# Two-layer encoder with latent and dilated attention and gated feed-forward

A Trainium2 kernel in Tile, and a series of changes to it. Each change is traced through the code, then its result is given.

The kernel runs two layers over a resident `[P, 2, D_MODEL]` activation tile `X`; each layer has latent-attention heads, dilated-attention heads, and a gated feed-forward with a three-tap convolution. `Weights` streams packed weights through four raw buffers and splits each unit into a rounded `hi` part on ScalarE and a remainder `lo` part on VectorE, so that three partial products per product recover the precision that one rounded product would lose. Attention is pipelined by `iteration`, which overlaps the scores of one head pair with the probability transposes and values of the previous one and with projection matmuls. The feed-forward loop issues `up(j)` and `gate(j)` for 22 column blocks and a delayed `down` for the first 18; the last four `down` blocks follow the loop. PSUM tiles come from the tags `S` (two slots), `A` and `O` (one each) and `acc` (four), and the framework derives every wait from tile accesses, while the `tc.manual_schedule` blocks take their engine order from the code.

## The inputs

The reference program's inputs, by name, type and shape:

~~~text
x: float32 [1, 256, 1024]
positions: int32 [1, 256]
rel_bias: float32 [32, 8]
attn_norm: float32 [2, 1024]
w_in: float32 [2, 1024, 2208]
g_cq: float32 [2, 384]
g_ckv: float32 [2, 256]
w_uq: float32 [2, 384, 768]
w_ukv: float32 [2, 256, 1024]
g_mla_q: float32 [2, 96]
g_mla_k: float32 [2, 96]
g_dil_q: float32 [2, 64]
g_dil_k: float32 [2, 64]
w_out: float32 [2, 1024, 1024]
ffn_norm: float32 [2, 1024]
w_up: float32 [2, 1024, 5632]
conv_w: float32 [2, 3, 5632]
conv_b: float32 [2, 5632]
w_down: float32 [2, 2816, 1024]
~~~

## The kernel

This version passes the check below. Parts that the changes do not touch are left out, as marked.

~~~python
import math
from contextlib import ExitStack
import numpy as np
import concourse.bass as bass
import concourse.tile as tile
from concourse import mybir
from concourse._compat import with_exitstack
F32 = mybir.dt.float32
F32R = mybir.dt.float32r
I32 = mybir.dt.int32
AF = mybir.ActivationFunctionType
ALU = mybir.AluOpType
AX = mybir.AxisListType
PSUM = bass.MemoryType.PSUM
DRAM = bass.MemoryType.DRAM
P = 128
LINE = 32
D_MODEL = 1024
SEQ = 256
DEPTH = 2
HEADS = 8
HD = 64
NOPE = 64
ROPE = 32
QK = NOPE + ROPE
Q_LORA = 384
KV_LORA = 256
D_FF = 2816
NF = D_FF // P
EPS = 1e-6
N_BUCKETS = 32
MAX_DIST = 1024
ROPE_THETA = 10000.0
PATTERNS = ((128, 1), (512, 4), (2048, 16))
W_BUFS = 6
W_SLACK = 1
LO_LAG = 1
RAW_BUFS = 4
RAW_COLS = 2048
FFN_LAG = 3
FFN_HOLD = 4
assert FFN_LAG <= FFN_HOLD
START = 5
COUNTS = [3, 4, 4, 4, 4, 4, 5, 4, 3]
SHARES = {2: (1, 1, 1), 3: (2, 1, 1), 4: (2, 2, 0), 5: (2, 3, 0)}
WARM = 8
FIRST = 5
OUT_ORDER = (0, 1, 2, 3, 4, 5, 6, 7)
CQ_KTS = ((0,), (1,), (2, 3), (4, 5), (6, 7))
O_CQ, O_CKV, O_Q, O_K, O_V = 0, 384, 672, 1184, 1696
def ffn_order():
    o = []
    for j in range(NF):
        o += [("gate", j), ("up", j)]
        if FFN_LAG <= j < NF + FFN_LAG - FFN_HOLD:
            o.append(("down", j - FFN_LAG))
    return o + [("down", j) for j in range(NF - FFN_HOLD, NF)]
FFN_AT = {u: i for i, u in enumerate(ffn_order())}
# ... lines 59 to 85 left out
PRM = {}
def _prm_layout():
    c = 0
    for l in range(DEPTH):
        for name, n in (("attn_norm", 8), ("ffn_norm", 8), ("g_cq", 3), ("g_ckv", 2),
                        ("conv_w", 3 * 44), ("conv_b", 44), ("g_dil_q", 1), ("g_dil_k", 1),
                        ("g_mla_q", 1), ("g_mla_k", 1), ("rope_q", 32), ("rope_k", 32)):
            PRM[name, l] = (c, c + n)
            c += n
    return c
N_PRM = _prm_layout()
# ... lines 97 to 111 left out
class Weights:
# ... lines 113 to 123 left out
    def gain(self, unit):
        name = {"uq": "g_cq", "ukv": "g_ckv"}.get(unit[1])
        if name is None:
            return None
        a = PRM[name, unit[0]][0] + unit[2][0]
        return self.prm[:, a:a + 1]
    def load(self):
# ... lines 131 to 134 left out
        r = self.raw_pool.tile([P, RAW_COLS], F32, name=f"raw{t}", tag="raw")
# ... lines 136 to 140 left out
    def split_hi(self):
        u = self.n_hi
        t, o, _ = self.where[u]
        n = self.units[u][-1]
        hi = self.w_pool.tile([P, 1024], F32R, name=f"wh{u}", tag="whi")
        g = self.gain(self.units[u])
        self.nc.scalar.activation(hi[:, :n], self.raw[t][:, o:o + n], AF.Copy, scale=1.0 if g is None else g)
        self.parts[u] = [hi]
        self.n_hi += 1
    def split_lo(self):
        u = self.n_lo
        t, o, last = self.where[u]
        n = self.units[u][-1]
        hi = self.parts[u][0]
        lo = self.w_pool.tile([P, 1024], F32R, name=f"wl{u}", tag="wlo")
        g = self.gain(self.units[u])
        raw, hi = self.raw[t][:, o:o + n], hi.bitcast(F32)[:, :n]
        if g is None:
            self.nc.vector.tensor_tensor(out=lo[:, :n], in0=raw, in1=hi, op=ALU.subtract)
        else:
            self.nc.vector.scalar_tensor_tensor(out=lo[:, :n], in0=raw, scalar=g, in1=hi,
                                                op0=ALU.mult, op1=ALU.subtract)
        self.parts[u].append(lo)
        self.n_lo += 1
        if last:
            del self.raw[t]
            self.load()
    def fill(self, most=1):
        limit = min(len(self.units), self.n_done + W_BUFS - W_SLACK)
        for _ in range(most):
            if self.n_hi < limit:
                self.split_hi()
            if self.n_lo < self.n_hi - LO_LAG:
                self.split_lo()
    def fill_hi(self):
        if self.n_hi < min(len(self.units), self.n_done + W_BUFS - W_SLACK):
            self.split_hi()
    def fill_lo(self):
        if self.n_lo < self.n_hi:
            self.split_lo()
    def get(self, u):
        while self.n_hi <= u:
            self.split_hi()
        while self.n_lo <= u:
            self.split_lo()
        return self.parts[u]
    def done(self, u):
        assert u == self.n_done
        del self.parts[u]
        self.n_done += 1
# ... lines 191 to 201 left out
def encoder(ctx: ExitStack, tc: tile.TileContext, wpk, x, prm, cst, oh, rb, pos, out):
    nc = tc.nc
    one = ctx.enter_context(tc.tile_pool(name="one", bufs=1))
    rawp = ctx.enter_context(tc.tile_pool(name="rawp", bufs=RAW_BUFS))
    wp = ctx.enter_context(tc.tile_pool(name="wp", bufs=W_BUFS))
    work = ctx.enter_context(tc.tile_pool(name="work", bufs=2))
    psa = ctx.enter_context(tc.tile_pool(name="psa", bufs=1, space=PSUM))
    dram = ctx.enter_context(tc.tile_pool(name="dram", bufs=1, space=DRAM))
    uid = [0]
    def nm(s):
        uid[0] += 1
        return f"{s}_{uid[0]}"
    def wide():
        return work.tile([P, 512], F32, name=nm("t2"), tag="t2", bufs=7)
    def mid():
        return work.tile([P, 256], F32, name=nm("t1"), tag="t1", bufs=9)
    def nat(n=512, tag="nat", bufs=3):
        return work.tile([P, 2, n], F32, name=nm(tag), tag=tag, bufs=bufs)
    def small(n, dt=F32):
        return work.tile([P, max(n, LINE)], dt, name=nm("s"), tag=f"s{n}_{dt}", bufs=8 if n <= 32 else 2)[:, :n]
    def few(n, tag, bufs=1):
        return work.tile([P, LINE], F32, name=nm(tag), tag=tag, bufs=bufs)[:, :n]
    def bank():
        return psa.tile([P, 512], F32, name=nm("S"), tag="S", bufs=2)
    def tbank():
        return psa.tile([P, 512], F32, name=nm("A"), tag="A", bufs=1)
    def obank():
        return psa.tile([P, 512], F32, name=nm("O"), tag="O", bufs=1)
    def acc():
        return psa.tile([P, 512], F32, name=nm("acc"), tag="acc", bufs=4)
    def tt(o, a, b, op):
        nc.vector.tensor_tensor(out=o, in0=a, in1=b, op=op)
    def ts(o, a, s1, op0, s2=None, op1=None):
        if op1 is None:
            nc.vector.tensor_scalar(out=o, in0=a, scalar1=s1, scalar2=None, op0=op0)
        else:
            nc.vector.tensor_scalar(out=o, in0=a, scalar1=s1, scalar2=s2, op0=op0, op1=op1)
    def stt(o, a, s, b, op0, op1):
        nc.vector.scalar_tensor_tensor(out=o, in0=a, scalar=s, in1=b, op0=op0, op1=op1)
    def act(o, a, f, **kw):
        nc.scalar.activation(o, a, f, **kw)
    def ptt(o, a, b, op):
        nc.gpsimd.tensor_tensor(out=o, in0=a, in1=b, op=op)
    def pts(o, a, s1, op0, s2=None, op1=None):
        if op1 is None:
            s2, op1 = (0.0, ALU.add) if op0 == ALU.mult else (1.0, ALU.mult)
        nc.gpsimd.tensor_scalar(out=o, in0=a, scalar1=s1, scalar2=s2, op0=op0, op1=op1)
    def pstt(o, a, s, b, op0, op1):
        t = small(a.free_size())
        t = t.rearrange("p (a b) -> p a b", b=a.shape[-1]) if len(a.shape) == 3 else t
        pts(t, a, s, op0)
        ptt(o, t, b, op1)
    mm = nc.tensor.matmul
    def rsqrt(o, v, n, neg=False, pool=False):
        mul, fma = (ptt, pstt) if pool else (tt, stt)
        i1, y = small(n, I32), small(n, I32)
        ts(i1, v.bitcast(I32), 1, ALU.logical_shift_right)
        ts(y, i1, -1.0, ALU.mult, float(0x5F3759DF), ALU.add)
        y = y.bitcast(F32)
        for it in range(3):
            a, b = small(n), small(n)
            mul(a, y, y, ALU.mult)
            last = it == 2
            flip = neg and last
            fma(b, a, 0.5 if flip else -0.5, v, ALU.mult, ALU.mult)
            z = o if last else small(n)
            fma(z, b, -1.5 if flip else 1.5, y, ALU.add, ALU.mult)
            y = z
    X = one.tile([P, 2, D_MODEL], F32, name="X")
    cst_s = one.tile([P, 160], F32, name="cst_s")[:, :152]
    prm_s = one.tile([P, -(-N_PRM // LINE) * LINE], F32, name="prm_s")[:, :N_PRM]
    W = Weights(nc, wpk, rawp, wp, prm_s)
    oh_s = wide()[:N_BUCKETS + 1]
    rb_s = one.tile([N_BUCKETS + 1, P], F32, name="rb_s")
    pos_s = one.tile([P, LINE], I32, name="pos_s")[:, :2]
    ones = one.tile([P, P], F32, name="ones")
    nc.vector.memset(ones, 1.0)
    warm = obank()
    for _ in range(WARM):
        nc.tensor.matmul(warm[:, :P], ones, ones, start=True, stop=True)
    def load_x(q, t, c):
        q.dma_start(X[:, t, 512 * c:512 * c + 512], x[t * P:t * P + P, 512 * c:512 * c + 512])
    nc.scalar.dma_start(cst_s, cst)
    load_x(nc.sync, 0, 0)
    load_x(nc.scalar, 1, 0)
    W.load()
    W.load()
    load_x(nc.sync, 0, 1)
    load_x(nc.sync, 1, 1)
    W.load()
    W.load()
    nc.sync.dma_start(pos_s, pos)
# ... lines 294 to 298 left out
    def par(name, l):
        a, b = PRM[name, l]
        return prm_s[:, a:b]
    R = P // HEADS
    scr = dram.tile([HEADS, R, 512], F32, name="scr")
    Bn = one.tile([P, HEADS, 384], F32, name="Bn")
    def bias_tables():
        pt = bank()
        mm(pt, rb_s, oh_s, start=True, stop=True)
        t = wide()
        act(t, pt, AF.Copy)
        nc.sync.dma_start(scr.rearrange("h r x -> (h r) x"), t)
        for g in range(P // R):
            nc.sync.dma_start(Bn[g * R:(g + 1) * R, :, :], bass.AP(
                tensor=scr.tensor, offset=scr.offset + 127 - g * R, ap=[[511, R], [R * 512, HEADS], [1, 384]]))
    cosg = one.tile([P, DEPTH, 2, 2, 32], F32, name="cosg")
    sing = one.tile([P, DEPTH, 2, 2, 32], F32, name="sing")
# ... lines 316 to 337 left out
    def rope_tables(rc, rh):
        sn, sh, cs = small(32), small(32), small(32)
        for o, a in ((sn, rc), (sh, rh)):
            tc.keep_in_program_order(nc.scalar.activation(o, a, AF.Sin))
        s2 = small(32)
        ptt(s2, sh, sh, ALU.mult)
        pts(cs, s2, -2.0, ALU.mult, 1.0, ALU.add)
        c3v = cs.rearrange("p (t f) -> p t f", t=2)
        s3v = sn.rearrange("p (t f) -> p t f", t=2)
        for l in range(DEPTH):
            for i, name in enumerate(("rope_q", "rope_k")):
                g = par(name, l)
                for half in range(2):
                    gb = g[:, 16 * half:16 * half + 16].unsqueeze(1).to_broadcast([P, 2, 16])
                    sl = slice(16 * half, 16 * half + 16)
                    ptt(cosg[:, l, i, :, sl], c3v, gb, ALU.mult)
                    if half:
                        pstt(sing[:, l, i, :, sl], s3v, -1.0, gb, ALU.mult, ALU.mult)
                    else:
                        ptt(sing[:, l, i, :, sl], s3v, gb, ALU.mult)
    gqk = one.tile([P, LINE], F32, name="gqk")[:, :DEPTH * 2].rearrange("p (l g) -> p l g", l=DEPTH)
    def gain_products():
        for l in range(DEPTH):
            ptt(gqk[:, l, 0:1], par("g_mla_q", l), par("g_mla_k", l), ALU.mult)
            ptt(gqk[:, l, 1:2], par("g_dil_q", l), par("g_dil_k", l), ALU.mult)
    def turn(src, nk, pt):
        for i in range(nk):
            nc.tensor.transpose(pt[:, i * P:(i + 1) * P], src[:, i * P:(i + 1) * P], ident)
        return pt
    def keep_T(pt, nk, gain, hi, lo, k0, tok):
        sl = slice(tok * P, tok * P + P)
        pv = pt[:, :nk * P].rearrange("p (k t) -> p k t", k=nk)
        if gain is not None:
            tv = wide()[:, :nk * P].rearrange("p (k t) -> p k t", k=nk)
            tt(tv, pv, gain.unsqueeze(2).to_broadcast([P, nk, P]), ALU.mult)
            pv = tv
        act(hi[:, k0:k0 + nk, sl], pv, AF.Copy)
        tt(lo[:, k0:k0 + nk, sl], pv, hi.bitcast(F32)[:, k0:k0 + nk, sl], ALU.subtract)
    def split_T(src, nk, gain, hi, lo, k0, tok, pt=None):
        keep_T(turn(src, nk, bank() if pt is None else pt), nk, gain, hi, lo, k0, tok)
    class State:
        pass
    def new_xT():
        s = State()
        s.both = work.tile([P, 2, 8, SEQ], F32R, name=nm("xhl"), tag="xhl", bufs=1)
        s.hi, s.lo = s.both[:, 0], s.both[:, 1]
        s.ss = small(4)
        return s
    def xT_turn(tok, c, pt=None):
        return turn(X[:, tok, 512 * c:512 * c + 512], 4, bank() if pt is None else pt)
    def xT_keep(s, gain, tok, c, pt):
        keep_T(pt, 4, gain[:, 4 * c:4 * c + 4], s.hi, s.lo, 4 * c, tok)
    def xT_square(s, tok, c):
        act(wide(), X[:, tok, 512 * c:512 * c + 512], AF.Square, accum_out=s.ss[:, 2 * c + tok:2 * c + tok + 1])
    def xT_part(s, gain, tok, c, pt=None):
        xT_keep(s, gain, tok, c, xT_turn(tok, c, pt))
        xT_square(s, tok, c)
    def xT_stats(s):
        t = small(2)
        ptt(t, s.ss[:, 0:2], s.ss[:, 2:4], ALU.add)
        s.ms = few(2, "ms", 2)
        s.e1 = few(2, "e1", 2)
        s.r = few(2, "r", 2)
        pts(s.ms, t, 1.0 / D_MODEL, ALU.mult, EPS, ALU.add)
        pts(s.e1, s.ms, EPS, ALU.mult)
        rsqrt(s.r, s.ms, 2)
    def group(units, kts, lhs, accs, width, off=0, toks_outer=False, drop=True, ktot=8, fill=True):
        steps = []
        def one_step(u, ks, tok):
            hi, lo = W.get(u)
            sl = slice(tok * P, tok * P + P)
            for i, k in enumerate(ks):
                rh = hi[:, i * width[0] + off:i * width[0] + off + width[1]]
                rl = lo[:, i * width[0] + off:i * width[0] + off + width[1]]
                o = accs[tok][:, :width[1]]
                mm(o, lhs.hi[:, k, sl], rh, start=k == 0, stop=False)
                mm(o, lhs.lo[:, k, sl], rh, start=False, stop=False)
                mm(o, lhs.hi[:, k, sl], rl, start=False, stop=k == ktot - 1)
        if toks_outer:
            order = [(u, t) for t in range(2) for u in range(len(units))]
        else:
            order = [(u, t) for u in range(len(units)) for t in range(2)]
        for u, t in order:
            def step(u=u, t=t):
                one_step(units[u], kts[u], t)
                if drop and t == 1:
                    W.done(units[u])
                if fill:
                    W.fill()
            steps.append(step)
        return steps
    def run(steps):
        for s in steps:
            s()
    class Heads:
        def __init__(self, l, mla, q, k, v, pairs, fq=None):
            self.fq = fq
            self.mla, self.qn, self.kn, self.v, self.pairs = mla, q, k, v, pairs
            self.gain = gqk[:, l, 0:1] if mla else gqk[:, l, 1:2]
            self.st = [State() for _ in range(HEADS)]
        def turns(self, i):
            return (i, i + 1) if self.mla else (i,)
        def turn_qk(self, i):
            pt = tbank()
            n = QK if self.mla else 2 * HD
            for o, src in ((0, self.qn), (SEQ, self.kn)):
                for t in range(2):
                    x = src[:, t, i, :] if self.mla else src[:, t, i * HD:(i + 2) * HD]
                    nc.tensor.transpose(pt[:n, o + t * P:o + t * P + P], x, ident)
            self.pt = pt
# ... lines 448 to 458 left out
        def scores(self, i):
            pair = self.st[i:i + 2]
            for s in pair:
                s.ps = bank()
            order = [(s, t) for t in range(2) for s in pair]
            if self.mla:
                order = [(s, t) for s in pair for t in range(2)]
            for s, t in order:
                mm(s.ps[:, t * SEQ:(t + 1) * SEQ], s.qk[0][:, t * P:t * P + P], s.qk[1], start=True, stop=True)
# ... lines 468 to 485 left out
        def exponents(self, i):
            s = self.st[i]
            src, mn, f = s.exp
            for t in range(2):
                act(s.p[:, t * SEQ:(t + 1) * SEQ], src[:, t * SEQ:(t + 1) * SEQ], AF.Exp,
                    scale=f[:, t:t + 1] if self.mla else -1.0, bias=mn[:, t:t + 1], accum_out=s.den[:, t:t + 1])
        def normalise(self, i):
            s = self.st[i]
            rd = small(2)
            nc.vector.reciprocal(rd, s.den)
            for t in range(2):
                ts(s.p[:, t * SEQ:(t + 1) * SEQ], s.p[:, t * SEQ:(t + 1) * SEQ], rd[:, t:t + 1], ALU.mult)
        def turn_p(self, i):
            s = self.st[i]
            pt = (obank if i % 2 else tbank)()
            for k in range(2):
                for t in range(2):
                    nc.tensor.transpose(pt[:, k * SEQ + t * P:k * SEQ + t * P + P],
                                        s.p[:, t * SEQ + k * P:t * SEQ + k * P + P], ident)
            s.pt = wide()
            act(s.pt, pt, AF.Copy)
        def values(self, i):
            self.o = obank()
            for k in range(2):
                for e in range(2):
                    mm(self.o[e * HD:(e + 1) * HD, :SEQ], self.v[:, k, (i + e) * HD:(i + e + 1) * HD],
                       self.st[i + e].pt[:, k * SEQ:(k + 1) * SEQ], start=k == 0, stop=k == 1)
        def keep_o(self, i):
            m = State()
            m.hi = work.tile([P, 1, SEQ], F32R, name=nm("mh"), tag="mh", bufs=6)
            m.lo = work.tile([P, 1, SEQ], F32R, name=nm("ml"), tag="ml", bufs=6)
            act(m.hi[:, 0, :], self.o[:, :SEQ], AF.Copy)
            tt(m.lo[:, 0, :], self.o[:, :SEQ], m.hi.bitcast(F32)[:, 0, :], ALU.subtract)
            self.pairs[i // 2 + (0 if self.mla else 4)] = m
    def layer(l, sx, late, bias):
# ... lines 521 to 530 left out
            def __init__(self):
                self.a = None
            def __getitem__(self, t):
                if self.a is None:
                    self.a = [acc(), acc()]
                return self.a[t]
        qd, kd = nat(), nat()
        ssd = work.tile([P, 2, 2, HEADS], F32, name=nm("ssd"), tag="ssd", bufs=1)
        fd = work.tile([P, 2, 2 * HEADS], F32, name=nm("fd"), tag="fd", bufs=1)
        def head_scale(dst, f, t):
            return f[:, 8 * t:8 * t + 8].unsqueeze(2).to_broadcast([P, HEADS, dst.shape[-1]])
        def d_evac(i, dst, t, a):
            act(dst[:, t, :], a, AF.Copy)
            sq = wide()
            act(sq, a, AF.Square)
            return sq
        def d_sum(i, t, sq):
            nc.vector.tensor_reduce(out=ssd[:, i, t, :], in_=sq.rearrange("p (h d) -> p h d", h=HEADS),
                                    axis=AX.X, op=ALU.add)
# ... lines 550 to 561 left out
        def d_factor(i, dst, toks=range(2)):
            rsqrt(fd[:, i, :], dv[i], 16, neg=i == 0, pool=True)
            for t in toks:
                d_scale(i, dst, t, ptt)
        def d_scale(i, dst, t, mul):
            v3 = dst[:, t, :].rearrange("p (h d) -> p h d", h=HEADS)
            mul(v3, v3, head_scale(v3, fd[:, i, :], t), ALU.mult)
        a_q, a_k, a_v = Accs(), Accs(), Accs()
        def v_evac(t):
            act(vd[:, t, :], a_v[t], AF.Copy, scale=sx.r[:, t:t + 1])
        pairs = {}
        cq, ckv = nat(tag="natb", bufs=1), nat(288, "ckv", 1)
        ssc = few(8, "ssc")
        cqT, ckvT = State(), State()
        cqT.hi = work.tile([P, 3, SEQ], F32R, name=nm("cqh"), tag="cqh", bufs=1)
        cqT.lo = work.tile([P, 3, SEQ], F32R, name=nm("cql"), tag="cql", bufs=1)
        ckvT.hi = work.tile([P, 2, SEQ], F32R, name=nm("ckh"), tag="ckh", bufs=1)
        ckvT.lo = work.tile([P, 2, SEQ], F32R, name=nm("ckl"), tag="ckl", bufs=1)
        krs = work.tile([P, 2, 32], F32, name=nm("krs"), tag="krs", bufs=1)
        qm = work.tile([P, 2, HEADS, QK], F32, name=nm("qm"), tag="qm", bufs=1)
        km = work.tile([P, 2, HEADS, QK], F32, name=nm("km"), tag="km", bufs=1)
# ... lines 583 to 589 left out
        kro = work.tile([P, 2, 32], F32, name=nm("kro"), tag="kro", bufs=1)
        a_cq, a_ckv = Accs(), Accs()
        def square_sum(src, n, col):
            junk = wide()
            nc.vector.tensor_tensor_reduce(out=junk[:, :n], in0=src, in1=src, op0=ALU.mult, op1=ALU.add,
                                           scale=1.0, scalar=0.0, accum_out=ssc[:, col:col + 1])
        def cq_evac(tok):
            act(cq[:, tok, :384], a_cq[tok][:, :384], AF.Copy)
            square_sum(cq[:, tok, :384], 384, tok)
        def ckv_evac(tok):
            act(ckv[:, tok, :288], a_ckv[tok][:, :288], AF.Copy)
            square_sum(ckv[:, tok, :256], 256, 2 + tok)
        def cq_turn(tok):
            split_T(cq[:, tok, :384], 3, None, cqT.hi, cqT.lo, 0, tok)
        def ckv_turn(tok):
            split_T(ckv[:, tok, :256], 2, None, ckvT.hi, ckvT.lo, 0, tok)
        def kv_scalars():
            v = small(2)
            pstt(v, ssc[:, 2:4], 1.0 / KV_LORA, sx.e1, ALU.mult, ALU.add)
            rsqrt(rkv, v, 2)
            w = small(2)
            pstt(w, ssc[:, 0:2], 1.0 / Q_LORA, sx.e1, ALU.mult, ALU.add)
            pts(e2, w, QK * EPS, ALU.mult)
        def kr_scale():
            for t in range(2):
                ts(krs[:, t, :], ckv[:, t, 256:288], sx.r[:, t:t + 1], ALU.mult)
                square_sum(krs[:, t, :], 32, 4 + t)
        def uq_evac(c, t, a):
            src = a[:, :384]
            act(qm[:, t, 4 * c:4 * c + 4, :], src.rearrange("p (h d) -> p h d", h=4), AF.Copy)
            sq = wide()
            act(sq[:, :384], src, AF.Square)
            nc.vector.tensor_reduce(out=ssq[:, t, 4 * c:4 * c + 4],
                                    in_=sq[:, :384].rearrange("p (h d) -> p h d", h=4), axis=AX.X, op=ALU.add)
        def ukv_evac(c, t, a):
            src = a.rearrange("p (h d) -> p h d", h=4)
            act(km[:, t, 4 * c:4 * c + 4, :NOPE], src[:, :, :NOPE], AF.Copy, scale=rkv[:, t:t + 1])
            sq = wide()
            sv = sq[:, :256].rearrange("p (h d) -> p h d", h=4)
            act(sv, src[:, :, :NOPE], AF.Square, scale=rkv[:, t:t + 1])
            if not vbox:
                vbox.append(nat())
            vo = vbox[0][:, t, 256 * c:256 * c + 256].rearrange("p (h d) -> p h d", h=4)
            act(vo, src[:, :, NOPE:], AF.Copy, scale=rkv[:, t:t + 1])
            nc.vector.tensor_reduce(out=ssk[:, t, 4 * c:4 * c + 4], in_=sv, axis=AX.X, op=ALU.add)
        def q_factor():
            v = small(16)
            for t in range(2):
                pts(v[:, 8 * t:8 * t + 8], ssq[:, t, :], 1.0, ALU.mult, e2[:, t:t + 1], ALU.add)
            rsqrt(fq, v, 16)
        def q_rope(t):
            a, b = mid(), mid()
            a3, b3 = (z.rearrange("p (h d) -> p h d", h=HEADS) for z in (a, b))
            src = qm[:, t, :, NOPE:]
            tt(a3, src, cosg[:, l, 0, t, :].unsqueeze(1).to_broadcast([P, HEADS, ROPE]), ALU.mult)
            tt(b3, src, sing[:, l, 0, t, :].unsqueeze(1).to_broadcast([P, HEADS, ROPE]), ALU.mult)
            tt(src[:, :, :16], a3[:, :, :16], b3[:, :, 16:], ALU.add)
            tt(src[:, :, 16:], a3[:, :, 16:], b3[:, :, :16], ALU.add)
        def k_rope():
            a, b = small(64), small(64)
            a3, b3 = (z.rearrange("p (t d) -> p t d", t=2) for z in (a, b))
            ptt(a3, krs, cosg[:, l, 1], ALU.mult)
            ptt(b3, krs, sing[:, l, 1], ALU.mult)
            ptt(kro[:, :, :16], a3[:, :, :16], b3[:, :, 16:], ALU.add)
            ptt(kro[:, :, 16:], a3[:, :, 16:], b3[:, :, :16], ALU.add)
        def k_factor():
            v, w = small(16), small(16)
            for t in range(2):
                pts(v[:, 8 * t:8 * t + 8], ssk[:, t, :], 1.0, ALU.mult, ssc[:, 4 + t:5 + t], ALU.add)
            pts(w, v, 1.0 / QK, ALU.mult, EPS, ALU.add)
            rsqrt(fk, w, 16)
        def k_scale(t):
            tt(km[:, t, :, :NOPE], km[:, t, :, :NOPE], head_scale(km[:, t, :, :NOPE], fk, t), ALU.mult)
            tt(km[:, t, :, NOPE:], kro[:, t, :].unsqueeze(1).to_broadcast([P, HEADS, ROPE]),
               head_scale(km[:, t, :, NOPE:], fk, t), ALU.mult)
        gc = group(u_cq, CQ_KTS, sx, a_cq, (384, 384), toks_outer=l > 0, fill=l > 0)
        gl = group(u_ckv, [(0, 1, 2), (3, 4, 5), (6, 7)], sx, a_ckv, (288, 288))
        gq = group(u_q, k2, sx, a_q, (512, 512))
        gk = group(u_k, k2, sx, a_k, (512, 512), fill=False)
        gv = group(u_v, k2, sx, a_v, (512, 512), fill=False)
        a_uq = [Accs(), Accs()]
        a_kv = [Accs(), Accs()]
# ... lines 672 to 675 left out
        if l == 0:
            with tc.manual_schedule(engines={mybir.EngineType.PE, mybir.EngineType.DVE, mybir.EngineType.Activation}):
                g0 = cst_s[:, P + 16:P + 24]
                pts_ = {}
                def T(t, p):
                    pts_[t, p] = turn(X[:, t, 256 * p:256 * p + 256], 2, (bank, bank, tbank, obank)[len(pts_) % 4]())
                def hi(t, p):
                    for k in (2 * p, 2 * p + 1):
                        act(sx.hi[:, k, t * P:t * P + P], pts_[t, p][:, (k % 2) * P:(k % 2) * P + P], AF.Copy,
                            scale=g0[:, k:k + 1])
                def lo(t, p):
                    for k in (2 * p, 2 * p + 1):
                        sl = slice(t * P, t * P + P)
                        stt(sx.lo[:, k, sl], pts_[t, p][:, (k % 2) * P:(k % 2) * P + P], g0[:, k:k + 1],
                            sx.hi.bitcast(F32)[:, k, sl], ALU.mult, ALU.subtract)
                W.split_hi()
                T(0, 0)
                hi(0, 0)
                W.split_hi()
                lo(0, 0)
                W.split_lo()
                T(1, 0)
                hi(1, 0)
                gc[0]()
                W.split_lo()
                T(0, 1)
                gc[2]()
                lo(1, 0)
                hi(0, 1)
                gc[1]()
                T(1, 1)
                W.split_hi()
                lo(0, 1)
                hi(1, 1)
                gc[3]()
                W.split_lo()
# ... lines 712 to 714 left out
                hi(0, 2)
                W.split_hi()
                T(1, 2)
                gc[5]()
# ... lines 719 to 724 left out
                hi(0, 3)
                W.split_hi()
                T(1, 3)
                gc[7]()
# ... lines 729 to 732 left out
                lo(1, 3)
                W.split_hi()
                gc[9]()
            cq_evac(0)
            cq_evac(1)
            run(gl[:1])
            cq_turn(0)
            for t in range(2):
                xT_square(sx, t, 0)
            run(gl[1:3])
            cq_turn(1)
            for t in range(2):
                xT_square(sx, t, 1)
            gain_products()
            xT_stats(sx)
            rope_tables(*angles)
            run(gl[3:5])
        else:
            run(spread(gc[:5], late))
            run(gc[5:6])
            cq_evac(0)
            run(gc[6:])
            run(gl[:1])
            cq_evac(1)
            cq_turn(0)
            run(gl[1:3])
            cq_turn(1)
            run(gl[3:5])
        ckv_evac(0)
        run(gl[5:])
        ckv_evac(1)
        run(gu[0][:2])
        ckv_turn(0)
        run(gu[0][2:4])
        ckv_turn(1)
        kv_scalars()
        kr_scale()
        k_rope()
        run(gu[0][4:])
        uq_evac(0, 0, a_uq[0][0])
        uq_evac(0, 1, a_uq[0][1])
        run(gu[1])
        uq_evac(1, 0, a_uq[1][0])
        uq_evac(1, 1, a_uq[1][1])
        run(gw[0])
        q_factor()
        ukv_evac(0, 0, a_kv[0][0])
        ukv_evac(0, 1, a_kv[0][1])
        run(gw[1])
        q_rope(0)
        q_rope(1)
# ... lines 784 to 802 left out
        started = set()
        def out_mm(k, t, c, final=False):
            hi, lo = W.get(u_out[k])
            if not accs:
# ... lines 807 to 815 left out
        def out_steps(k):
            def step(t, c):
                out_mm(k, t, c)
                if t == 1 and c == 1:
                    W.done(u_out[k])
            return [lambda t=t, c=c: step(t, c) for c in range(2) for t in range(2)]
# ... lines 822 to 824 left out
        def idle():
            pass
        sq = {}
        def d_begin(i, dst, t, a):
            sq[i, t] = d_evac(i, dst, t, a)
        def d_end(i, t):
            d_sum(i, t, sq.pop((i, t)))
            if t:
                d_var(i)
        extras = {
# ... lines 835 to 837 left out
            2: ([lambda: d_end(1, 0), lambda: d_end(1, 1)], [lambda: d_factor(1, kd, ())], []),
            3: ([lambda: d_scale(1, kd, 0, tt), lambda: d_scale(1, kd, 1, tt)], [], []),
        }
        sf = new_xT()
        gf = par("ffn_norm", l)
        hd = Heads(l, False, qd, kd, vd, pairs)
        seq = [(h, i) for h in (hm, hd) for i in range(0, HEADS, 2)]
        def iteration(n):
            todo = steps[:COUNTS[n]]
            del steps[:COUNTS[n]]
            prev = seq[n - 1] if n else None
            cur = seq[n] if n < HEADS else None
            nxt = seq[n + 1] if n + 1 < HEADS else None
            turns = list(nxt[0].turns(nxt[1])) if nxt else []
            kind = 2 if not prev else 3 if len(turns) == 2 else len(todo)
            share = list(SHARES[kind]) if kind in SHARES and len(todo) == sum(SHARES[kind]) else [2, len(todo) - 2, 0]
            def gemm():
                k = share.pop(0) if share else 0
                run(todo[:k])
                del todo[:k]
            def turn_next():
                if turns:
                    i = turns.pop(0)
                    nxt[0].turn_qk(i)
                    nxt[0].keep_qk(i)
            early, middle, late_ = extras.get(n, ([], [], []))
            if cur:
                cur[0].scores(cur[1])
                cur[0].maxima(cur[1])
                cur[0].maxima(cur[1] + 1)
            if prev:
                prev[0].turn_p(prev[1])
                prev[0].turn_p(prev[1] + 1)
            run(early)
            if not early:
                W.fill_lo()
            if cur:
                cur[0].exponents(cur[1])
            if n == 3:
                v_evac(0)
                v_evac(1)
            gemm()
            turn_next()
            if cur:
                cur[0].exponents(cur[1] + 1)
                cur[0].normalise(cur[1])
            if early:
                W.fill_lo()
            if prev:
                prev[0].values(prev[1])
                prev[0].keep_o(prev[1])
            run(middle)
            W.fill_hi()
            gemm()
            turn_next()
            if cur:
                cur[0].normalise(cur[1] + 1)
            run(late_)
            W.fill_lo()
            W.fill_hi()
            gemm()
            assert not todo
        with tc.manual_schedule(engines={mybir.EngineType.PE, mybir.EngineType.DVE, mybir.EngineType.Activation}):
            for n in range(HEADS + 1):
                iteration(n)
            run(steps)
            run(ou[5][2:])
            W.fill_hi()
            W.fill_lo()
            def out_end(t, c):
                out_mm(7, t, c, final=True)
                xs = X[:, t, 512 * c:512 * c + 512]
                tt(xs, accs[t][c], xs, ALU.add)
            def gained(t, c, pt):
                tv = wide()
                pv = tv.rearrange("p (k t) -> p k t", k=4)
                tt(pv, pt.rearrange("p (k t) -> p k t", k=4),
                   gf[:, 4 * c:4 * c + 4].unsqueeze(2).to_broadcast([P, 4, P]), ALU.mult)
                act(sf.hi[:, 4 * c:4 * c + 4, t * P:t * P + P], pv, AF.Copy)
                return pv
            def low(t, c, pv):
                sl = slice(t * P, t * P + P)
                tt(sf.lo[:, 4 * c:4 * c + 4, sl], pv, sf.hi.bitcast(F32)[:, 4 * c:4 * c + 4, sl], ALU.subtract)
            out_end(0, 0)
            out_end(1, 0)
            run(ou[6][2:3])
            pv0 = gained(0, 0, xT_turn(0, 0))
            run(ou[6][3:])
            pv1 = gained(1, 0, xT_turn(1, 0))
            W.fill_hi()
# ... lines 928 to 932 left out
            W.done(u_out[7])
            xT_square(sf, 0, 0)
            W.fill_hi()
            W.fill_lo()
            xT_square(sf, 1, 0)
        r2b = work.tile([P, SEQ], F32, name=nm("r2b"), tag="r2b", bufs=1)
        def ffn_scale():
            xT_stats(sf)
            ob = obank()
            dg = mid()
            for t in range(2):
                ts(dg[:, t * P:t * P + P], ident, sf.r[:, t:t + 1], ALU.mult)
            mm(ob[:, :SEQ], ones, dg, start=True, stop=True)
            act(r2b, ob[:, :SEQ], AF.Copy)
        gates = {}
        cw, cb = par("conv_w", l), par("conv_b", l)
        def up(j, pu, ks=range(8)):
            for half in range(2):
                u = u_f + FFN_AT[("gate", "up")[half], j]
                hi, lo = W.get(u)
                o = pu[half]
                for k in ks:
                    kp = slice(k * P, k * P + P)
                    if j < 2:
                        mm(o[:, :SEQ], hi[:, kp], sf.hi[:, k, :], start=k == 0, stop=False)
                        mm(o[:, :SEQ], hi[:, kp], sf.lo[:, k, :], start=False, stop=False)
                        mm(o[:, :SEQ], lo[:, kp], sf.hi[:, k, :], start=False, stop=k == 7)
                        continue
                    mm(o.rearrange("p (g t) -> p g t", g=2), hi[:, kp], sf.both[:, :, k, :], start=k == 0, stop=False)
                    mm(o[:, :SEQ], lo[:, kp], sf.hi[:, k, :], start=False, stop=k == 7)
                if ks[-1] == 7:
                    W.done(u)
        def gate(j, pu):
            s, y, c = wide(), wide(), wide() if j >= 2 else None
            for g in range(2):
                sg, pg = s[:, g * SEQ:(g + 1) * SEQ], pu[g][:, :SEQ]
                if j < 2:
                    tt(sg, pg, r2b, ALU.mult)
                    continue
                cg = c[:, g * SEQ:(g + 1) * SEQ]
                act(cg, pu[g][:, SEQ:], AF.Copy)
                tt(sg, pg, cg, ALU.add)
            if j >= 2:
                tt(s.rearrange("p (g t) -> p g t", g=2), s.rearrange("p (g t) -> p g t", g=2),
                   r2b.unsqueeze(1).to_broadcast([P, 2, SEQ]), ALU.mult)
            for g in range(2):
                b = j + NF * g
                act(y[:, g * SEQ:(g + 1) * SEQ], s[:, g * SEQ:(g + 1) * SEQ], AF.Identity,
                    scale=cw[:, 44 + b:45 + b], bias=cb[:, b:b + 1])
            W.fill(2)
            for g in range(2):
                b = j + NF * g
                yg, sg = y[:, g * SEQ:(g + 1) * SEQ], s[:, g * SEQ:(g + 1) * SEQ]
                stt(yg[:, 1:], sg[:, :SEQ - 1], cw[:, b:b + 1], yg[:, 1:], ALU.mult, ALU.add)
                stt(yg[:, :SEQ - 1], sg[:, 1:], cw[:, 88 + b:89 + b], yg[:, :SEQ - 1], ALU.mult, ALU.add)
            sl, gt = mid(), mid()
            act(sl, y[:, :SEQ], AF.Silu)
            W.fill(2)
            tt(gt, sl, y[:, SEQ:], ALU.mult)
            m = State()
            m.hi = work.tile([P, 1, SEQ], F32R, name=nm("mh"), tag="mh", bufs=6)
            m.lo = work.tile([P, 1, SEQ], F32R, name=nm("ml"), tag="ml", bufs=6)
            act(m.hi[:, 0, :], gt, AF.Copy)
            W.fill(2)
            tt(m.lo[:, 0, :], gt, m.hi.bitcast(F32)[:, 0, :], ALU.subtract)
            gates[j] = m
        box = {}
        def down_mm(j, t, c):
            hi, lo = W.get(u_f + FFN_AT["down", j])
            m = gates[j]
            sl = slice(t * P, t * P + P)
            cs = slice(512 * c, 512 * c + 512)
            o = box["a"][t][c]
            mm(o, m.hi[:, 0, sl], hi[:, cs], start=j == 0, stop=False)
            mm(o, m.lo[:, 0, sl], hi[:, cs], start=False, stop=False)
            mm(o, m.hi[:, 0, sl], lo[:, cs], start=False, stop=j == NF - 1)
        def down(j):
            for t in range(2):
                for c in range(2):
                    down_mm(j, t, c)
            W.done(u_f + FFN_AT["down", j])
        first = [[acc(), acc()], [bank(), bank()]]
        with tc.manual_schedule(engines={mybir.EngineType.PE, mybir.EngineType.DVE, mybir.EngineType.Activation}):
            up(0, first[0], range(4))
            W.fill_hi()
            W.fill_lo()
            pv2 = gained(0, 1, xT_turn(0, 1, tbank()))
            up(1, first[1], range(4))
            pv3 = gained(1, 1, xT_turn(1, 1, obank()))
            low(0, 1, pv2)
            low(1, 1, pv3)
            xT_square(sf, 0, 1)
            xT_square(sf, 1, 1)
        for j in range(NF):
            if j < 2:
                pu = first[j]
                up(j, pu, range(4, 8))
            else:
                pu = [bank(), bank()] if j % 2 else [tbank(), obank()]
                up(j, pu)
            if j == 0:
                continue
            if j == 1:
                ffn_scale()
                gate(0, first[0])
            gate(j, pu)
            if j == 1:
                box["a"] = [[acc(), acc()], [acc(), acc()]]
            if FFN_LAG <= j < NF + FFN_LAG - FFN_HOLD:
                down(j - FFN_LAG)
        held = list(range(NF - FFN_HOLD, NF))
# ... lines 1044 to 1047 left out
        def finish(t, c, a=0, b=512):
            xs = X[:, t, 512 * c + a:512 * c + b]
            tt(xs, box["a"][t][c][:, a:b], xs, ALU.add)
            if last:
                nc.sync.dma_start(out[t * P:t * P + P, 512 * c + a:512 * c + b], xs)
# ... lines 1053 to 1055 left out
        if last:
            for j, t, c in order:
                down_mm(j, t, c)
                if j == held[-1]:
                    finish(t, c)
            for j in held:
                down_mm(j, 1, 1)
            finish(1, 1, 0, 256)
            finish(1, 1, 256, 512)
            return None, []
        order += [(j, 1, 1) for j in held]
        for j, t, c in order:
# ... lines 1068 to 1099 left out
        def put(name, a):
            c0, c1 = PRM[name, l]
            prm[:a.shape[0], c0:c1] = a
# ... lines 1103 to 1124 left out
def kernel(**inputs):
# ... lines 1126 to 1129 left out
    args = [nc.dram_tensor(k, v.shape, mybir.dt.from_np(v.dtype), kind="ExternalInput").ap()
            for k, v in arrays.items()]
    args.append(nc.dram_tensor("out_0_dram", (SEQ, D_MODEL), mybir.dt.float32, kind="ExternalOutput").ap())
# ... lines 1133 to 1137 left out
~~~

## The check

Each version is built for the chip and then run in the instruction-level simulator with its race detector on. The run must end, and the outputs must be finite and agree with the reference within bounds. A version can fail by a data race (a PSUM bank conflict among them), a semaphore race, a deadlock, NaN or inf, wrong values, a read of memory that it has not written, or a refusal by the build. The simulator fills memory that was never written with NaN and refuses most reads of bytes that still belong to an earlier tile. Tile gives a tile its slot at its first write; tiles of one tag take their slots in the order in which the code first writes them, while other ready work may be reordered; a deadlock over slots is found when the kernel is built.

## Change 1, to the kernel above

This one passes the check and is taken as given; a later change starts from it.

~~~diff
--- before.py
+++ after.py
@@ -277,8 +277,10 @@
     ones = one.tile([P, P], F32, name="ones")
     nc.vector.memset(ones, 1.0)
     warm = obank()
-    for _ in range(WARM):
-        nc.tensor.matmul(warm[:, :P], ones, ones, start=True, stop=True)
+    def keep_warm(n):
+        for _ in range(n):
+            nc.tensor.matmul(warm[:, :P], ones, ones, start=True, stop=True)
+    keep_warm(WARM)
     def load_x(q, t, c):
         q.dma_start(X[:, t, 512 * c:512 * c + 512], x[t * P:t * P + P, 512 * c:512 * c + 512])
     nc.scalar.dma_start(cst_s, cst)
@@ -605,7 +607,7 @@
             split_T(ckv[:, tok, :256], 2, None, ckvT.hi, ckvT.lo, 0, tok)
         def kv_scalars():
             v = small(2)
-            pstt(v, ssc[:, 2:4], 1.0 / KV_LORA, sx.e1, ALU.mult, ALU.add)
+            stt(v, ssc[:, 2:4], 1.0 / KV_LORA, sx.e1, ALU.mult, ALU.add)
             rsqrt(rkv, v, 2)
             w = small(2)
             pstt(w, ssc[:, 0:2], 1.0 / Q_LORA, sx.e1, ALU.mult, ALU.add)
@@ -688,14 +690,16 @@
                         sl = slice(t * P, t * P + P)
                         stt(sx.lo[:, k, sl], pts_[t, p][:, (k % 2) * P:(k % 2) * P + P], g0[:, k:k + 1],
                             sx.hi.bitcast(F32)[:, k, sl], ALU.mult, ALU.subtract)
-                W.split_hi()
                 T(0, 0)
+                keep_warm(2)
                 hi(0, 0)
                 W.split_hi()
                 lo(0, 0)
                 W.split_lo()
                 T(1, 0)
+                keep_warm(1)
                 hi(1, 0)
+                W.split_hi()
                 gc[0]()
                 W.split_lo()
                 T(0, 1)
@@ -743,8 +747,8 @@
             cq_turn(1)
             for t in range(2):
                 xT_square(sx, t, 1)
+            xT_stats(sx)
             gain_products()
-            xT_stats(sx)
             rope_tables(*angles)
             run(gl[3:5])
         else:
@@ -869,6 +873,7 @@
                 prev[0].turn_p(prev[1])
                 prev[0].turn_p(prev[1] + 1)
             run(early)
+            run(middle)
             if not early:
                 W.fill_lo()
             if cur:
@@ -886,7 +891,6 @@
             if prev:
                 prev[0].values(prev[1])
                 prev[0].keep_o(prev[1])
-            run(middle)
             W.fill_hi()
             gemm()
             turn_next()
@@ -951,6 +955,16 @@
                 u = u_f + FFN_AT[("gate", "up")[half], j]
                 hi, lo = W.get(u)
                 o = pu[half]
+                if j == 0 and ks[0] == 0:
+                    for part in range(2):
+                        for k in ks:
+                            kp = slice(k * P, k * P + P)
+                            if part:
+                                mm(o[:, :SEQ], hi[:, kp], sf.lo[:, k, :], start=False, stop=False)
+                                continue
+                            mm(o[:, :SEQ], hi[:, kp], sf.hi[:, k, :], start=k == 0, stop=False)
+                            mm(o[:, :SEQ], lo[:, kp], sf.hi[:, k, :], start=False, stop=False)
+                    continue
                 for k in ks:
                     kp = slice(k * P, k * P + P)
                     if j < 2:
~~~

## Change 2, on top of change 1

~~~diff
--- before.py
+++ after.py
@@ -954,26 +954,12 @@
             for half in range(2):
                 u = u_f + FFN_AT[("gate", "up")[half], j]
                 hi, lo = W.get(u)
-                o = pu[half]
-                if j == 0 and ks[0] == 0:
-                    for part in range(2):
-                        for k in ks:
-                            kp = slice(k * P, k * P + P)
-                            if part:
-                                mm(o[:, :SEQ], hi[:, kp], sf.lo[:, k, :], start=False, stop=False)
-                                continue
-                            mm(o[:, :SEQ], hi[:, kp], sf.hi[:, k, :], start=k == 0, stop=False)
-                            mm(o[:, :SEQ], lo[:, kp], sf.hi[:, k, :], start=False, stop=False)
-                    continue
+                o = pu[half][:, :SEQ] if len(pu) == 2 else pu[0][:, half * SEQ:(half + 1) * SEQ]
                 for k in ks:
                     kp = slice(k * P, k * P + P)
-                    if j < 2:
-                        mm(o[:, :SEQ], hi[:, kp], sf.hi[:, k, :], start=k == 0, stop=False)
-                        mm(o[:, :SEQ], hi[:, kp], sf.lo[:, k, :], start=False, stop=False)
-                        mm(o[:, :SEQ], lo[:, kp], sf.hi[:, k, :], start=False, stop=k == 7)
-                        continue
-                    mm(o.rearrange("p (g t) -> p g t", g=2), hi[:, kp], sf.both[:, :, k, :], start=k == 0, stop=False)
-                    mm(o[:, :SEQ], lo[:, kp], sf.hi[:, k, :], start=False, stop=k == 7)
+                    mm(o, hi[:, kp], sf.hi[:, k, :], start=k == 0, stop=False)
+                    mm(o, hi[:, kp], sf.lo[:, k, :], start=False, stop=False)
+                    mm(o, lo[:, kp], sf.hi[:, k, :], start=False, stop=k == 7)
                 if ks[-1] == 7:
                     W.done(u)
         def gate(j, pu):
~~~

The change makes `up` issue the same three matmuls into one 256-column region for every `j`, dropping the `sf.both` matmul and the regrouped order for `j == 0`. Two things are to be checked: whether the matmuls write every PSUM column that `gate` reads for each `j`, and whether `sf.lo` is complete for the chunks that `up(0, first[0], range(4))` reads.

For `j < 2`, `first[j]` is a pair, so `o` is `pu[half][:, :SEQ]`, and `gate` reads only `pu[g][:, :SEQ]`. From `j == 2` on `pu` is still a pair, `[tbank(), obank()]` for even `j`, so `up` writes columns 0 to 255 of each tile and nothing else. The untouched `gate` still executes `act(cg, pu[g][:, SEQ:], AF.Copy)`. Columns 256 to 511 came from the dropped `sf.both` matmul, and no instruction writes them now.

The first such read is in `gate(2, pu)` at `g == 0`, on the `A` tile. That tag has one slot, last held by the tile of `xT_turn(0, 1, tbank())`, whose four transposes filled 512 columns. The upper 256 still belong to that earlier tile.

The version it starts from already reads chunks 0 to 3 of `sf.lo` inside `up(0, first[0], range(4))`. The diff only interleaves those reads with the `hi` products, and each still waits on its writer. That place holds, but the read in `gate(2, pu)` is refused, and a chip would add stale transposes to `sg`.

Verdict: it reads memory that it has not written, or goes out of bounds.

Result: the version read memory that it had not written, or went out of bounds.

~~~text
RuntimeError: Attempt to read data for psum tensor A_446_1998 (id: 102) accessed memory that's potentially conflicting with
  - A_408_1813 (line 227, id: 95)
~~~

## Change 3, to the kernel above

~~~diff
--- before.py
+++ after.py
@@ -379,8 +379,8 @@
         pass
     def new_xT():
         s = State()
-        s.both = work.tile([P, 2, 8, SEQ], F32R, name=nm("xhl"), tag="xhl", bufs=1)
-        s.hi, s.lo = s.both[:, 0], s.both[:, 1]
+        s.hi = work.tile([P, 8, SEQ], F32R, name=nm("xh"), tag="xh", bufs=1)
+        s.lo = work.tile([P, 8, SEQ], F32R, name=nm("xl"), tag="xl", bufs=1)
         s.ss = small(4)
         return s
     def xT_turn(tok, c, pt=None):
@@ -950,30 +950,21 @@
             for half in range(2):
                 u = u_f + FFN_AT[("gate", "up")[half], j]
                 hi, lo = W.get(u)
-                o = pu[half]
+                o = pu[half][:, :SEQ] if len(pu) == 2 else pu[0][:, half * SEQ:(half + 1) * SEQ]
                 for k in ks:
                     kp = slice(k * P, k * P + P)
-                    if j < 2:
-                        mm(o[:, :SEQ], hi[:, kp], sf.hi[:, k, :], start=k == 0, stop=False)
-                        mm(o[:, :SEQ], hi[:, kp], sf.lo[:, k, :], start=False, stop=False)
-                        mm(o[:, :SEQ], lo[:, kp], sf.hi[:, k, :], start=False, stop=k == 7)
-                        continue
-                    mm(o.rearrange("p (g t) -> p g t", g=2), hi[:, kp], sf.both[:, :, k, :], start=k == 0, stop=False)
-                    mm(o[:, :SEQ], lo[:, kp], sf.hi[:, k, :], start=False, stop=k == 7)
+                    mm(o, hi[:, kp], sf.hi[:, k, :], start=k == 0, stop=False)
+                    mm(o, hi[:, kp], sf.lo[:, k, :], start=False, stop=False)
+                    mm(o, lo[:, kp], sf.hi[:, k, :], start=False, stop=k == 7)
                 if ks[-1] == 7:
                     W.done(u)
         def gate(j, pu):
-            s, y, c = wide(), wide(), wide() if j >= 2 else None
-            for g in range(2):
-                sg, pg = s[:, g * SEQ:(g + 1) * SEQ], pu[g][:, :SEQ]
-                if j < 2:
-                    tt(sg, pg, r2b, ALU.mult)
-                    continue
-                cg = c[:, g * SEQ:(g + 1) * SEQ]
-                act(cg, pu[g][:, SEQ:], AF.Copy)
-                tt(sg, pg, cg, ALU.add)
-            if j >= 2:
-                tt(s.rearrange("p (g t) -> p g t", g=2), s.rearrange("p (g t) -> p g t", g=2),
+            s, y = wide(), wide()
+            if len(pu) == 2:
+                for g in range(2):
+                    tt(s[:, g * SEQ:(g + 1) * SEQ], pu[g][:, :SEQ], r2b, ALU.mult)
+            else:
+                tt(s.rearrange("p (g t) -> p g t", g=2), pu[0].rearrange("p (g t) -> p g t", g=2),
                    r2b.unsqueeze(1).to_broadcast([P, 2, SEQ]), ALU.mult)
             for g in range(2):
                 b = j + NF * g
@@ -1028,7 +1019,7 @@
                 pu = first[j]
                 up(j, pu, range(4, 8))
             else:
-                pu = [bank(), bank()] if j % 2 else [tbank(), obank()]
+                pu = [tbank() if j == 2 else bank()]
                 up(j, pu)
             if j == 0:
                 continue
~~~

The change splits `s.both` into separate `xh` and `xl` tiles, uses three 256-column matmuls throughout `up`, and packs both halves into one PSUM bank from `j == 2` on. Two things are to be checked: whether the second half's `start` leaves the first half's finished sums intact, and whether the `S` and `A` slots free up in the order `up` and `gate` need.

From `j == 2` on, `pu` has one tile, and `o` is columns 0 to 255 for `half == 0` and 256 to 511 for `half == 1`, 2 KiB together. `up` runs there with all eight `k`, so 24 matmuls of the first half precede the second half's `start`, and accesses to one bank of one tile keep their code order. The Trainium skill ("PSUM — Partial Sum Buffer") states that a starting matmul clears the bank's written bits and leaves its data. No later matmul targets columns 0 to 255, so the finished sums stay. For `j < 2`, each half has its own bank, so the split into `range(4)` and `range(4, 8)` keeps its bits.

`first[1]` holds both `S` slots until `gate(1, pu)` reads them. `j == 2` takes `A`, whose previous tile `gained(0, 1, ...)` has read. `j == 3` and `j == 4` take the two `S` slots released by `gate` at `j == 1`. Each later `up(j)` needs the slot that `gate` read at `j - 2`, coded one whole block earlier. Every wait points backwards. The single multiply in `gate` reads 512 columns, all written.

Verdict: it passes the check.

Result: the version passed the check.

## Change 4, on top of change 3

~~~diff
--- before.py
+++ after.py
@@ -379,8 +379,8 @@
         pass
     def new_xT():
         s = State()
-        s.hi = work.tile([P, 8, SEQ], F32R, name=nm("xh"), tag="xh", bufs=1)
-        s.lo = work.tile([P, 8, SEQ], F32R, name=nm("xl"), tag="xl", bufs=1)
+        s.both = work.tile([P, 2, 8, SEQ], F32R, name=nm("xhl"), tag="xhl", bufs=1)
+        s.hi, s.lo = s.both[:, 0], s.both[:, 1]
         s.ss = small(4)
         return s
     def xT_turn(tok, c, pt=None):
@@ -1019,7 +1019,7 @@
                 pu = first[j]
                 up(j, pu, range(4, 8))
             else:
-                pu = [tbank() if j == 2 else bank()]
+                pu = [bank(), bank()] if j % 2 else [tbank(), obank()]
                 up(j, pu)
             if j == 0:
                 continue
~~~

The change restores the combined `xhl` tile with `s.hi` and `s.lo` as views and gives each `up` from `j == 2` on two PSUM banks. Two things are to be checked: whether `up` and `gate` address the same columns of `pu` when it holds two banks, and whether the `S`, `A` and `O` slots are released before each new pair is first written.

`up` selects `pu[half][:, :SEQ]` when `len(pu) == 2`, and `gate` then reads `pu[g][:, :SEQ]` for `g` in `range(2)`. Every `pu` is now a pair: `first[0]`, `first[1]`, `[tbank(), obank()]` or `[bank(), bank()]`. Half 0 accumulates 24 matmuls in columns 0 to 255 of one bank and half 1 does so in another, so each `start` clears only its own bank's bits. Columns 256 to 511 are neither written by `up` nor read by `gate`. The operands `s.hi` and `s.lo` are disjoint planes of `s.both`, 8 KiB per partition each.

At `j == 2`, the `A` slot's previous tile was read by `gained(0, 1, ...)`, and the `O` slot's tile `ob` was read by `act(r2b, ob[:, :SEQ], AF.Copy)` in `ffn_scale`. At `j == 3`, both `S` slots held `first[1]`, read by `gate(1, pu)`. After that each pair returns to the tags used at `j - 2`, whose `gate` stands in the code before `up(j - 1)`. That `gate` needs no PSUM result later than its own `up`, so no wait closes a circle.

Verdict: it passes the check.

Result: the version passed the check.

## Change 5, on top of change 4

~~~diff
--- before.py
+++ after.py
@@ -605,7 +605,7 @@
             split_T(ckv[:, tok, :256], 2, None, ckvT.hi, ckvT.lo, 0, tok)
         def kv_scalars():
             v = small(2)
-            pstt(v, ssc[:, 2:4], 1.0 / KV_LORA, sx.e1, ALU.mult, ALU.add)
+            stt(v, ssc[:, 2:4], 1.0 / KV_LORA, sx.e1, ALU.mult, ALU.add)
             rsqrt(rkv, v, 2)
             w = small(2)
             pstt(w, ssc[:, 0:2], 1.0 / Q_LORA, sx.e1, ALU.mult, ALU.add)
@@ -1019,7 +1019,7 @@
                 pu = first[j]
                 up(j, pu, range(4, 8))
             else:
-                pu = [bank(), bank()] if j % 2 else [tbank(), obank()]
+                pu = [tbank() if j == 2 else bank()]
                 up(j, pu)
             if j == 0:
                 continue
~~~

The change moves the first `v` of `kv_scalars` to VectorE through `stt` and gives each `up` from `j == 2` on one PSUM bank holding both halves. Two things are to be checked: whether the gate half's sums in `pu[0]` survive the `start` of the up half, and whether `stt` sees complete `ssc[:, 2:4]` and `sx.e1` values.

With one tile in `pu`, `up` places the gate half in `pu[0][:, 0:256]` and the up half in `pu[0][:, 256:512]`. The `half` loop finishes `k` 0 to 7 of the gate half before it begins the up half, and same-bank accesses of one tile keep that order. The up half's `start` clears written bits across the bank but no data (the Trainium skill, "PSUM — Partial Sum Buffer"), and no matmul returns to the lower columns. `gate` takes its `else` branch and reads 512 written columns. The slots suffice: `A` serves `j == 2`, the two `S` slots freed by `gate(1, pu)` serve `j == 3` and `j == 4`, and each later tile needs the one that `gate` read at `j - 2`.

`square_sum` writes `ssc` columns 2 and 3 from the two `ckv_evac` calls, both coded before `kv_scalars()`. The version it starts from reads `sx.e1` at this same statement. Both are SBUF tiles from `few` that start at partition 0, so one VectorE instruction may take them together, and tile dependencies make it wait for GpSimd's write of `sx.e1`. The result is still a product with `1.0 / KV_LORA` plus `sx.e1`.

Verdict: it passes the check.

Result: the version passed the check.
